# A change to a kernel

A Trainium2 kernel in raw Bass for eight cores. Each change is traced through the code before it is run; then its result is given, and at the end why.

## The inputs

From the reference program:

~~~python
D_MODEL = 2048
BATCH = 4
SEQ = 2048
DEPTH = 1
DEC_BATCH = 128
DEC_SEQ = 4
D_A = D_MODEL // 2
D_B = D_MODEL - D_A
DK = 128
H_A = D_A // DK
DV = D_A // H_A
CONV_W = 3
N_META = 16
CHUNK = 64
D_FF = -(-8 * D_MODEL // (3 * 256)) * 256
ALPHA = (2 * DEPTH) ** 0.25
BETA = (8 * DEPTH) ** -0.25
LN_EPS = 1e-5
RMS_EPS = 1e-6
N_IN = 2 * H_A * DK + 2 * H_A * DV + 3 * D_B
def setup_inputs(seed: int = 0) -> dict:
    key = jax.random.key(seed)
    ks = jax.random.split(key, 24)
    nrm = lambda i, shape: jax.random.normal(ks[i], shape, jnp.float32)
    col_scale = jnp.concatenate([
        jnp.ones((2 * H_A * DK,)),
        jnp.full((H_A * DV,), BETA),
        jnp.ones((H_A * DV + 2 * D_B,)),
        jnp.full((D_B,), BETA),
    ]).astype(jnp.float32)
    return {
        "x_prompt": nrm(0, (BATCH, SEQ, D_MODEL)),
        "x_sample": nrm(1, (DEC_BATCH, DEC_SEQ, D_MODEL)),
        "state_hgrn": 0.5 * nrm(2, (DEPTH, DEC_BATCH, H_A, DK, DV)),
        "state_conv": nrm(3, (DEPTH, DEC_BATCH, CONV_W - 1, D_B)),
        "meta_tokens": nrm(4, (N_META, D_MODEL)),
        "ln0_g": 1.0 + 0.02 * nrm(5, (D_MODEL,)),
        "ln0_b": 0.02 * nrm(6, (D_MODEL,)),
        "w_in": nrm(7, (DEPTH, D_MODEL, N_IN)) * D_MODEL ** -0.5 * col_scale,
        "b_f": 0.1 * nrm(8, (DEPTH, H_A * DK)),
        "lb_param": 0.1 * nrm(9, (DEPTH + 1, H_A * DK)),
        "gnorm_g": 1.0 + 0.02 * nrm(10, (DEPTH, H_A * DV)),
        "conv_w": nrm(11, (DEPTH, CONV_W, D_B)) * CONV_W ** -0.5,
        "w_o": nrm(12, (DEPTH, D_MODEL, D_MODEL)) * D_MODEL ** -0.5 * BETA,
        "ln1_g": 1.0 + 0.02 * nrm(13, (DEPTH, D_MODEL)),
        "ln1_b": 0.02 * nrm(14, (DEPTH, D_MODEL)),
        "w_gate": nrm(15, (DEPTH, D_MODEL, D_FF)) * D_MODEL ** -0.5,
        "w_up": nrm(16, (DEPTH, D_MODEL, D_FF)) * D_MODEL ** -0.5,
        "w_down": nrm(17, (DEPTH, D_FF, D_MODEL)) * D_FF ** -0.5 * BETA,
        "ln2_g": 1.0 + 0.02 * nrm(18, (DEPTH, D_MODEL)),
        "ln2_b": 0.02 * nrm(19, (DEPTH, D_MODEL)),
    }
~~~

## The kernel

This version passes the check below. Parts that the changes do not touch are left out, as marked.

~~~python
import os
import numpy as np
from contextlib import ExitStack
import concourse.bass as bass
import concourse.mybir as mybir
from concourse.bass_utils import run_bass_kernel_spmd
F32 = mybir.dt.float32
BF16 = mybir.dt.bfloat16
AF = mybir.ActivationFunctionType
ALU = mybir.AluOpType
D = 2048
KC = 16
NH = 8
DFF = 5632
NIN = 7168
ALPHA = 2.0 ** 0.25
LN_EPS = 1e-5
RMS_EPS = 1e-6
TO = 1090
OC = 2
SC = 1026
TP = 1040
NSLOT = 3
SLOTW = 4096
OWN_GROUPS = [(0, 512), (512, 1024), (1024, 1090)]
PRE_GROUPS = [(0, 512), (512, 1024), (1024, 1040)]
H_GROUPS = [(2, 365), (365, 728), (728, 1090)]
OWN_TILES = [(OC + 128 * j, 128) for j in range(8)] + [(SC, 64)]
# ... lines 29 to 52 left out
class Sig:
    def __init__(self, sem, keys, step=1):
        self.sem = sem
        self.at = {k: step * (i + 1) for i, k in enumerate(keys)}
    def part(self, first, n):
        p = Sig(self.sem, ())
        p.at = {i: self.at[first + i] for i in range(n)}
        return p
def ffn_steps():
    steps = [("gu", 0, 0), ("gu", 0, 1)]
    for g in range(1, NFG):
# ... lines 64 to 66 left out
        steps.append(("gu", g, 1))
    steps.append(("dn", NFG - 1, 0))
    return steps
# ... lines 70 to 81 stand in the diff
        units.append(("col", 256, "w_in", 1024 + 256 * u))
    for u in range(4):
        units.append(("col", 256, "w_in", 2048 + 256 * u))
    for H in range(2):
# ... lines 86 to 93 left out
        for j in range(4 * H, 4 * H + 4):
            units.append(("col", 128, "w_in", 5120 + 128 * j))
            units.append(("col", 128, "w_in", 6144 + 128 * j))
            units.append(("col", 128, "w_in", 4096 + 128 * j))
    for n in range(8):
# ... lines 99 to 106 stand in the diff
                    units.append(("row", 2048, "w_down", 512 * gg + 256 * v))
    return units
UNITS = weight_units()
U_V = 4
# ... lines 111 to 126 stand in the diff
def build_nc():
    nc = bass.Bass("TRN2", target_bir_lowering=False)
    def din(name, shape):
        return nc.dram_tensor(name, shape, F32, kind="ExternalInput").ap()
    def dout(name, shape):
        return nc.dram_tensor(name, shape, F32, kind="ExternalOutput").ap()
# ... lines 133 to 135 left out
    w_gate = din("w_gate", [D, DFF]); w_up = din("w_up", [D, DFF]); w_down = din("w_down", [DFF, D])
    ln0_g = din("ln0_g", [D]); ln0_b = din("ln0_b", [D]); ln1_g = din("ln1_g", [D]); ln1_b = din("ln1_b", [D])
# ... lines 138 to 143 left out
    mats = {"w_in": w_in, "w_o": w_o, "w_gate": w_gate, "w_up": w_up, "w_down": w_down}
    es = ExitStack()
    with es:
        def sb(name, shape, dt=F32):
            return es.enter_context(nc.sbuf_tensor(name, shape, dt))
        arA = sb("arA", [128, KC * TO], BF16)
        arB = sb("arB", [128, KC * TO], BF16)
        NC_W = 17564
        arC = sb("arC", [128, NC_W], F32)
# ... lines 153 to 155 left out
        Sf = sb("Sf", [128, NH, 128], F32)
        Sb = sb("Sb", [128, NH, 128], BF16)
        cst = sb("cst", [128, NCONST], F32)
        identb = sb("identb", [128, 128], BF16)
# ... lines 160 to 163 left out
        lp = sb("lp", [128, 2, NH], F32)
        C1o = sb("C1o", [128, NH, 8], F32); C2o = sb("C2o", [128, NH, 8], F32)
        C1p = sb("C1p", [128, NH, 9], F32); C2p = sb("C2p", [128, NH, 9], F32)
# ... lines 167 to 172 stand in the diff
        ps = es.enter_context(nc.psum_tensor("ps", [128, 8, 512], F32))
        psb = ps[:].bitcast(BF16)
        xnT_pre = arA[:, 0:KC * TP].rearrange("p (k t) -> p k t", k=KC)
        aT = arA[:].rearrange("p (k t) -> p k t", k=KC)
        xnT = arB[:].rearrange("p (k t) -> p k t", k=KC)
        hT = xnT
# ... lines 179 to 194 left out
        resid = [arC[:, 2048 * j:2048 * (j + 1)] for j in range(8)] + [rsamp[:]]
        Sin = [misc[:, 512 * i:512 * (i + 1)].rearrange("p (h v) -> p h v", h=4) for i in range(4)]
        Sjb = [misc[:, 2048 + 256 * i:2048 + 256 * (i + 1)].bitcast(BF16).rearrange("p (h v) -> p h v", h=4) for i in range(4)]
        lnA = misc[:, 0:2048]; lnB = misc[:, 2048:4096]
# ... lines 199 to 204 stand in the diff
        gsq = misc[:, 3584:4096]
        gon = misc[:, 4096:4608]
# ... lines 207 to 225 left out
        noml = cols[:, 56:64]
        g0c = cols[:, 64:80]; b0c = cols[:, 80:96]; g1c = cols[:, 96:112]; b1c = cols[:, 112:128]
# ... lines 228 to 237 stand in the diff
        def sem(name):
            return es.enter_context(nc.semaphore(name))
        def sig(name, keys, step=1):
            return Sig(sem(name), list(keys), step)
# ... lines 242 to 246 left out
        bar = sem("bar")
        ld_cst = sem("ld_cst"); ld_vec = sem("ld_vec"); ld_sc = sem("ld_sc")
        vec_t = sem("vec_t"); vec_c = sem("vec_c"); lb_d = sem("lb_d"); lb_a = sem("lb_a"); omlf_d = sem("omlf_d")
        cols_d = sem("cols_d"); masks = sem("masks"); sct_t = sem("sct_t"); sct_a = sem("sct_a"); sf0 = sem("sf0")
        ld_x = [sem("ld_x%d" % i) for i in range(4)]
# ... lines 252 to 258 stand in the diff
        pv_fm = sig("pv_fm", range(18)); pv_ev = sig("pv_ev", range(18))
        ps_t = sig("ps_t", range(9)); ps_ka = sig("ps_ka", range(9)); ps_kv = sig("ps_kv", range(9))
        ps_tm = sig("ps_tm", range(9)); ps_S = sig("ps_S", range(9))
# ... lines 262 to 275 left out
        a_rs = sig("a_rs", gla9); a_on = sig("a_on", gla9); a_out = sig("a_out", gla9)
        a_si = sig("a_si", range(2)); a_ks = sig("a_ks", range(2))
        st_sp = sem("st_sp")
# ... lines 279 to 291 stand in the diff
        ld_s3 = [sem("ld_s3%d" % i) for i in range(4)]; st_s3 = [sem("st_s3%d" % i) for i in range(4)]; st_y2 = [sem("st_y2%d" % i) for i in range(2)]
        u_km = sig("u_km", range(16)); u_kv = sig("u_kv", range(16)); u_de = sig("u_de", range(16)); u_S = sig("u_S", range(16))
        y_bn = ln_bn.part(NLN + 9, 9); y_mv = ln_mv.part(NLN + 9, 9); y_lg = ln_lg.part(NLN + 9, 9); y_rs = ln_rs.part(NLN + 9, 9)
        y_nb = ln_nb.part(NLN + 9, 9); y_xn = ln_xn.part(NLN + 9, 10); y_g = n_gs.part(9, 10); y_b = n_bs.part(9, 8)
        st_y = sem("st_y")
        unit_done = {}
# ... lines 298 to 300 left out
        for H in range(2):
            for i in range(4):
# ... lines 303 to 306 left out
                unit_done[U_H[H] + 14 + 3 * i] = (b_fm, 4 * H + i)
            for i in range(2):
# ... lines 309 to 315 stand in the diff
            ffn_unit[(kind, g, half)] = u
            if kind == "gu":
# ... lines 318 to 322 left out
            u += n
        def barrier(e, k):
# ... lines 325 to 331 stand in the diff
        def tensor_program(e):
            def fm(wv, cb, xT, groups, banks):
# ... lines 334 to 346 left out
            def ln_transposes(src, R, b0):
                ins = None
                for kb in range(KC):
                    ins = e.transpose(out=ps[:, b0 + kb // 4, (kb % 4) * 128:(kb % 4) * 128 + R],
                                      in_=src[:R, kb * 128:(kb + 1) * 128], identity=ident[:R, :R])
                return ins
            def ln0_T(t):
# ... lines 354 to 358 left out
                ln_transposes(xst[ln_slot(t)], LN_ROWS[t], ln_bank(t)).then_inc(ln_T.sem)
            e.wait_ge(ld_cst, 16)
            e.wait_ge(ld_vec, 128)
            e.transpose(out=ps[:, 1, 0:120], in_=vecs[0:120, :], identity=ident[:120, :120]).then_inc(vec_t)
# ... lines 363 to 372 left out
            for h in range(NH):
                u = h // 2
                w_wait(e, u)
                if h > 0:
                    e.wait_ge(pz_sg.sem, pz_sg.at[h - 1])
                fm(unit_view(u), 128 * (h % 2), xnT_pre, PRE_GROUPS, [0, 1, 2]).then_inc(pz_fm.sem)
# ... lines 379 to 383 left out
            for half in range(2):
                for ti, (c0, R) in enumerate(PRE_TILES):
                    n = 9 * half + ti
                    if ti == 0:
                        w_wait(e, U_V + 2 * half)
                        w_wait(e, U_V + 2 * half + 1)
                    if n >= 3:
                        e.wait_ge(pv_ev.sem, pv_ev.at[n - 3])
                    v_tile([unit_view(U_V + 2 * half), unit_view(U_V + 2 * half + 1)], xnT_pre, c0, R, n % 3).then_inc(pv_fm.sem)
# ... lines 393 to 489 left out
            for H in range(2):
                b = U_H[H]
                for i in range(4):
                    h = 4 * H + i
                    w_wait(e, b + 2 * i)
# ... lines 495 to 499 left out
                    fm(unit_view(b + 2 * i), 0, xnT, OWN_GROUPS, [0, 1, 2]).then_inc(z_fm.sem)
                    w_wait(e, b + 2 * i + 1)
                    if i > 0:
                        e.wait_ge(q_si.sem, q_si.at[(h - 1, 1)])
                    fm(unit_view(b + 2 * i + 1), 0, xnT, OWN_GROUPS, [3, 4, 5]).then_inc(q_fm.sem)
                w_wait(e, b + 8)
                w_wait(e, b + 9)
                for ti, (c0, R) in enumerate(OWN_TILES):
                    if ti >= 2:
                        e.wait_ge(v_ev.sem, v_ev.at[(H, ti - 2)])
                    v_tile([unit_view(b + 8), unit_view(b + 9)], xnT, c0, R, 6 + ti % 2).then_inc(v_fm.sem)
                for i in range(4):
                    h = 4 * H + i
                    if i % 2 == 0:
                        w_wait(e, b + 10 + i // 2)
# ... lines 515 to 520 left out
                    fm(unit_view(b + 10 + i // 2), 128 * (i % 2), xnT, OWN_GROUPS, [0, 1, 2] if i % 2 == 0 else [3, 4, 5]).then_inc(g_fm.sem)
# ... lines 522 to 524 left out
                for jj in range(4):
                    j = 4 * H + jj
                    w_wait(e, b + 12 + 3 * jj)
                    if jj > 0:
                        e.wait_ge(b_y.sem, b_y.at[j - 1])
                    fm(unit_view(b + 12 + 3 * jj), 0, xnT, OWN_GROUPS, [0, 1, 2]).then_inc(c_fm.sem)
                    gla_piece(H, 3 * jj + 1)
                    w_wait(e, b + 13 + 3 * jj)
                    e.wait_ge(c_ev.sem, c_ev.at[j])
                    fm(unit_view(b + 13 + 3 * jj), 0, xnT, OWN_GROUPS, [0, 1, 2]).then_inc(x_fm.sem)
                    gla_piece(H, 3 * jj + 2)
                    w_wait(e, b + 14 + 3 * jj)
                    e.wait_ge(x_u.sem, x_u.at[j])
                    fm(unit_view(b + 14 + 3 * jj), 0, xnT, OWN_GROUPS, [0, 1, 2]).then_inc(b_fm.sem)
# ... lines 539 to 544 left out
            e.wait_ge(a_out.sem, a_out.at[(1, 8)])
            for j in range(8):
# ... lines 547 to 571 stand in the diff
                    e.wait_ge(u_S.sem, u_S.at[j - 1])
                for h in range(NH):
                    ins = e.matmul(ps[:, 6 + h // 4, (h % 4) * 128:(h % 4 + 1) * 128], lhsT=km3[:64, h, :],
                                   rhs=vs_all[:64, h * 128:(h + 1) * 128], start=True, stop=True)
# ... lines 576 to 599 stand in the diff
                chunks = [(g - 1, kc) for kc in range(4)] if last else []
                chunks += [(g, kc) for kc in range(4)]
                for i in range(len(chunks) // 2):
                    w_wait(e, ud + i)
                e.wait_ge(f_ac.sem, f_ac.at[12 * g + 11])
                for x in range(36):
# ... lines 606 to 615 stand in the diff
                        ins = e.matmul(ps[:R, dn_bank(m), :], lhsT=actT[gg % 2][:, kc, c0:c0 + R],
                                       rhs=unit_view(ud + i // 2)[:, i % 2, 512 * n:512 * (n + 1)],
# ... lines 618 to 624 left out
        def scalar_program(e):
            def act(out, in_, func, scale=1.0, bias=0.0):
                return e.activation(out=out, in_=in_, func=func, bias=bias, scale=scale)
            def rstd(sm, mv, R, mv_sig, lg_sig, rs_sig, t):
                e.wait_ge(mv_sig.sem, mv_sig.at[t])
                act(sm[:R, 2:3], mv[:R, 1:2], AF.Ln, bias=LN_EPS).then_inc(lg_sig.sem)
                e.wait_ge(lg_sig.sem, lg_sig.at[t])
                act(sm[:R, 0:1], sm[:R, 2:3], AF.Exp, scale=-0.5).then_inc(rs_sig.sem)
            def ln0_norm(t):
# ... lines 634 to 637 left out
                act(xt[:R], xt[:R], AF.Identity, scale=sm_[q][:R, 0:1], bias=sm_[q][:R, 1:2]).then_inc(ln_xn.sem)
            def ln_evac(dstT, pieces, b0, gc, bc):
                ins = None
                for kb in range(KC):
                    if (kb // 4) % 2 == 0:
                        for (r0, nr, c0) in pieces:
                            o = (kb % 4) * 128 + r0
                            ins = act(dstT[:, kb, c0:c0 + nr], ps[:, b0 + kb // 4, o:o + nr], AF.Identity,
                                      scale=gc[:, kb:kb + 1], bias=bc[:, kb:kb + 1])
                return ins
            def ln0_evac(t):
                e.wait_ge(ln_T.sem, ln_T.at[t])
                ln_evac(xnT_pre if t < 9 else xnT, ln_pieces(t), ln_bank(t), g0c, b0c).then_inc(ln_ea.sem)
# ... lines 651 to 662 left out
            act(scT.rearrange("p j s -> p (j s)"), ps[:, 0, 0:256], AF.Copy).then_inc(sct_a)
# ... lines 664 to 669 left out
            for h in range(NH):
# ... lines 671 to 681 left out
                act(tt[1][:, 16:TP], tt[0][:, 16:TP], AF.Ln, scale=nomlf[:, h:h + 1], bias=1.0).then_inc(pz_ln.sem)
# ... lines 683 to 762 left out
            def samp_copy(H, j):
                sl, n = j % 4, 16 * H + j
                e.wait_ge(ld_si[sl], 16 * (n // 4 + 1))
                if n >= 4:
                    e.wait_ge(si_o.sem, n - 3)
                act(Sjb[sl], Sin[sl], AF.Copy).then_inc(si_b.sem)
# ... lines 769 to 794 left out
            for H in range(2):
                for i in range(4):
                    head(H, i)
                for ti, (c0, R) in enumerate(OWN_TILES):
                    e.wait_ge(v_fm.sem, v_fm.at[(H, ti)])
                    act(v_tok[:R, ti, 0:512], ps[:R, 6 + ti % 2, 0:512], AF.Copy).then_inc(v_ev.sem)
# ... lines 801 to 808 left out
                for jj in range(4):
# ... lines 810 to 820 left out
                    act(ulast_s[:, j, :].rearrange("p (s t) -> p s t", t=2),
                        tt[2][:, 0:96].rearrange("p (s t) -> p s t", t=6)[:, :, 4:6], AF.Copy).then_inc(x_ul.sem)
                    gla_piece(H, 3 * jj + 3)
            e.wait_ge(f_t1, 1)
            act(cout2, ps[:2, 0:2, :].rearrange("p b c -> p (b c)"), AF.Copy).then_inc(f_c1)
            e.wait_ge(f_t2, 1)
            act(cout, ps[:32, 2:4, :].rearrange("p b c -> p (b c)"), AF.Copy).then_inc(f_c2)
            barrier(e, 2)
# ... lines 829 to 853 stand in the diff
                e.wait_ge(y_rs.sem, y_rs.at[t])
                act(sm_[q][:R, 1:2], sm_[q][:R, 3:4], AF.Copy, scale=sm_[q][:R, 0:1]).then_inc(y_nb.sem)
                e.wait_ge(y_nb.sem, y_nb.at[t])
                for a0, a1 in LN2_PARTS[t]:
                    act(resid[t][:R, a0:a1], resid[t][:R, a0:a1], AF.Identity,
                        scale=sm_[q][:R, 0:1], bias=sm_[q][:R, 1:2]).then_inc(y_xn.sem)
        def vector_program(e):
            def tensor(out, in0, in1, op):
                return e.tensor_tensor(out=out, in0=in0, in1=in1, op=op)
            def scalar(out, in0, s1, op0, s2=None, op1=None):
                if op1 is None:
                    return e.tensor_scalar(out=out, in0=in0, scalar1=s1, scalar2=None, op0=op0)
                return e.tensor_scalar(out=out, in0=in0, scalar1=s1, scalar2=s2, op0=op0, op1=op1)
            def fused(out, in0, s, in1, op0, op1):
                return e.scalar_tensor_tensor(out=out, in0=in0, scalar=s, in1=in1, op0=op0, op1=op1)
            def stats(src, R, q, t, bn_sig, mv_sig):
                for i in range(4):
                    ins = e.bn_stats(out=stt_[q][:R, i, :], in_=src[:R, i * 512:(i + 1) * 512])
                ins.then_inc(bn_sig.sem)
                e.wait_ge(bn_sig.sem, bn_sig.at[t])
                e.bn_aggr(out=mv_[q][:R, :], in_=stt_[q][:R].rearrange("p a b -> p (a b)")).then_inc(mv_sig.sem)
            def neg_mean(R, q, t, mv_sig, rs_sig, nb_sig):
                e.wait_ge(mv_sig.sem, mv_sig.at[t])
                e.wait_ge(rs_sig.sem, rs_sig.at[t])
                fused(sm_[q][:R, 1:2], mv_[q][:R, 0:1], -1.0, sm_[q][:R, 0:1], ALU.mult, ALU.mult).then_inc(nb_sig.sem)
            def ln0_stats(t):
                q, R = t % 4, LN_ROWS[t]
                e.wait_ge(ld_x[ln_slot(t)], 16 * (len(ln_prev_in_slot(t)) + 1))
                stats(xst[ln_slot(t)], R, q, t, ln_bn, ln_mv)
# ... lines 883 to 889 stand in the diff
                    if (kb // 4) % 2 == 1:
                        for (r0, nr, c0) in pieces:
                            o = (kb % 4) * 128 + r0
                            ins = scalar(dstT[:, kb, c0:c0 + nr], ps[:, b0 + kb // 4, o:o + nr], gc[:, kb:kb + 1], ALU.mult,
                                         s2=bc[:, kb:kb + 1], op1=ALU.add)
                return ins
            def ln0_evac(t):
                e.wait_ge(ln_T.sem, ln_T.at[t])
                ln_evac(xnT_pre if t < 9 else xnT, ln_pieces(t), ln_bank(t), g0c, b0c).then_inc(ln_ed.sem)
# ... lines 899 to 913 left out
            e.memset(Sf[:], 0.0).then_inc(sf0)
# ... lines 915 to 925 left out
            for h in range(NH):
# ... lines 927 to 932 left out
                e.tensor_tensor_scan(out=tt[2][:, 0:TP], data0=mask_pre[:, :], data1=tt[1][:, 0:TP],
                                     initial=0.0, op0=ALU.mult, op1=ALU.add).then_inc(pz_b.sem)
# ... lines 935 to 941 left out
                fused(ka_pre[:, h, 16:TP], tt[0][:, 16:TP], omlf[:, h:h + 1], tt[3][:, 16:TP], ALU.mult, ALU.mult).then_inc(pz_ka.sem)
# ... lines 943 to 1041 left out
            for H in range(2):
# ... lines 1043 to 1050 left out
                for jj in range(4):
# ... lines 1052 to 1070 left out
                    fused(cv[:, 0:1024], U[:, 1:1025], cw[:, j, 1:2], cv[:, 0:1024], ALU.mult, ALU.add).then_inc(x_t2.sem)
# ... lines 1072 to 1075 left out
                    fused(cvs, Us[:, :, 1:5], cw[:, j, 1:2], cvs, ALU.mult, ALU.add).then_inc(x_s1.sem)
                    e.wait_ge(x_s1.sem, x_s1.at[j])
                    fused(cvs, Us[:, :, 0:4], cw[:, j, 0:1], cvs, ALU.mult, ALU.add).then_inc(x_cv.sem)
# ... lines 1079 to 1081 left out
                    tensor(aT[:, 8 + j, OC + 510:OC + 1022], ps[:, 1, 0:512], cv[:, 510:1022], ALU.mult)
                    tensor(aT[:, 8 + j, OC + 1022:OC + 1024], ps[:, 2, 0:2], cv[:, 1022:1024], ALU.mult)
# ... lines 1084 to 1150 stand in the diff
                return e.bn_stats(out=stt_[t % 4][:R, n, :], in_=resid[t][:R, n * 512:(n + 1) * 512])
            def ln2_gain(t):
                R = OWN_TILES[t][1]
                for i, (a0, a1) in enumerate(LN2_PARTS[t]):
                    e.wait_ge(y_xn.sem, y_xn.at[t + i])
                    tensor(resid[t][:R, a0:a1], resid[t][:R, a0:a1], lnA[:R, a0:a1], ALU.mult).then_inc(y_g.sem)
            def down(g):
                if g > 0:
                    e.wait_ge(f_ad.sem, f_ad.at[dn_first(g) - 1])
# ... lines 1160 to 1162 left out
            def down_last():
                first = dn_first(NFG - 1)
                e.wait_ge(f_ad.sem, f_ad.at[first - 1])
                e.wait_ge(ld_A, 48)
                for t in range(9):
# ... lines 1168 to 1176 left out
                    e.bn_aggr(out=mv_[q][:R, :], in_=stt_[q][:R].rearrange("p a b -> p (a b)")).then_inc(y_ag.sem)
                    e.wait_ge(y_ag.sem, y_ag.at[t])
                    scalar(sm_[q][:R, 3:4], mv_[q][:R, 0:1], -1.0, ALU.mult).then_inc(y_mv.sem)
                ln2_gain(8)
                e.wait_ge(ld_B, 48)
                for i, (a0, a1) in enumerate(LN2_PARTS[8]):
                    e.wait_ge(y_g.sem, y_g.at[8 + i])
                    tensor(resid[8][:64, a0:a1], resid[8][:64, a0:a1], lnB[:64, a0:a1], ALU.add).then_inc(y_bl.sem)
# ... lines 1185 to 1190 left out
                    down_last()
        def gpsimd_program(e):
# ... lines 1193 to 1204 stand in the diff
            e.wait_ge(masks, 2)
            e.memset(mask_own[:, OC:OC + 1024].rearrange("p (c t) -> p c t", t=128)[:, :, 0:1], 0.0)
            e.memset(mask_own[:, SC:SC + 64].rearrange("p (c t) -> p c t", t=4)[:, :, 0:1], 0.0)
# ... lines 1208 to 1221 stand in the diff
                e.tensor_tensor(out=resid[t][:R], in0=resid[t][:R], in1=lnB[:R], op=ALU.add).then_inc(y_b.sem)
        def sync_program(e):
            for t in range(NLN):
                before = ln_prev_in_slot(t)
                if before:
                    e.wait_ge(ln_T.sem, ln_T.at[before[-1]])
                e.dma_start(out=xst[ln_slot(t)][:LN_ROWS[t]], in_=xsrc[t]).then_inc(ld_x[ln_slot(t)], 16)
            barrier(e, 1)
            for H in range(2):
                for j in range(16):
# ... lines 1232 to 1234 left out
                    if j == 4:
                        e.wait_ge(a_S.sem, a_S.at[(H, 7)])
                        e.dma_start(out=s_p[4 * H:4 * H + 4].rearrange("h k v -> k h v"), in_=Sf[:, 4 * H:4 * H + 4, :]).then_inc(st_sp, 16)
# ... lines 1238 to 1240 left out
            e.wait_ge(f_c2, 1)
            e.dma_start(out=c_s, in_=cout).then_inc(st_c, 16)
# ... lines 1243 to 1258 stand in the diff
                        e.wait_ge(st_s3[j % 4], 16 * (j // 4))
                    e.dma_start(out=Sin3[j % 4], in_=sh[j].rearrange("h k v -> k h v")).then_inc(ld_s3[j % 4], 16)
# ... lines 1261 to 1265 left out
            e.dma_start(out=lnA, in_=ln2_g.partition_broadcast(128)).then_inc(ld_A, 16)
            e.dma_start(out=lnB, in_=ln2_b.partition_broadcast(128)).then_inc(ld_B, 16)
            for t in range(8):
                e.wait_ge(y_b.sem, y_b.at[t])
                e.dma_start(out=ydst[t], in_=resid[t]).then_inc(st_y, 16)
            for i, (a0, a1) in enumerate(LN2_PARTS[8]):
                e.wait_ge(y_bl.sem, y_bl.at[i])
                e.dma_start(out=y_samp[:, a0:a1], in_=resid[8][:64, a0:a1]).then_inc(st_y2[i], 16)
# ... lines 1274 to 1341 left out
    R = res.results
# ... lines 1343 to 1358 left out
~~~

## The check

Each version is built for the chip and then run in the instruction-level simulator with its race detector on. The run must end, and the outputs must be finite and agree with the reference within bounds. A version can fail by a data race, a semaphore race, a deadlock, NaN or inf, wrong values, a read of memory that it has not written, or a refusal by the build. The simulator fills memory that was never written with NaN and refuses most reads of bytes that still belong to an earlier tile.

## Change 1, to the kernel above

~~~diff
--- before.py
+++ after.py
@@ -70,12 +70,19 @@
 FFN_STEPS = ffn_steps()
 LN2_PARTS = [[(0, 2048)]] * 8 + [[(0, 1024), (1024, 2048)]]
 N_DN = 36 * (NFG - 1)
+DN_WIDE = 108
+LN1_READY = {0: 2, 2: 5, 4: 8}
+SAMP_STEPS = [13 + 2 * j for j in range(16)]
 def dn_first(g):
     return 36 * g if g < NFG - 1 else 36 * (NFG - 2)
 def dn_tile(x, last):
     return (x % 4, x // 4) if last else (x // 9, x % 9)
+def wo_bank(m):
+    return m % 8 if m < 27 else m % 4
+def gu_block(x):
+    return x // 2, x % 2
 def dn_bank(m):
-    return 4 + m % 2 if m < 72 else 4 + m % 4
+    return 4 + m % 2 if m < DN_WIDE else 4 + m % 4
 def weight_units():
     units = []
     for u in range(4):
@@ -99,8 +106,12 @@
         units.append(("col", 256, "w_o", 256 * n))
     for kind, g, u in FFN_STEPS:
         if kind == "gu":
-            units.append(("col", 256, "w_gate", 512 * g + 256 * u))
-            units.append(("col", 256, "w_up", 512 * g + 256 * u))
+            if g == 0 and u == 0:
+                units.append(("pair", 128, "", 0))
+                units.append(("pair", 128, "", 128))
+            else:
+                units.append(("col", 256, "w_gate", 512 * g + 256 * u))
+                units.append(("col", 256, "w_up", 512 * g + 256 * u))
         else:
             for gg in ([g] if g < NFG - 1 else [NFG - 2, NFG - 1]):
                 for v in range(2):
@@ -111,16 +122,22 @@
 U_H = [8, 32]
 U_WO = 56
 U_F = 64
-U_GROWN = 66
-GROWN_ORDER = [3, 4, 0, 1, 2]
+U_GROWN = 65
+WO_SLOTS = [2, 0, 1, 5, 6, 7, 2, 0]
+GROWN_ORDER = [3, 4, 2, 0, 1]
 def unit_slot(u):
-    return u % NSLOT if u < U_GROWN else GROWN_ORDER[(u - U_GROWN) % 5]
+    if u < U_WO:
+        return u % NSLOT
+    if u < U_F:
+        return WO_SLOTS[u - U_WO]
+    return 1 if u < U_GROWN else GROWN_ORDER[(u - U_GROWN) % 5]
 def unit_uses():
-    fills, last, out = {}, {}, []
+    value, last, out = {}, {}, []
     for u in range(len(UNITS)):
         s = unit_slot(u)
-        out.append((fills.get(s, 0), last.get(s)))
-        fills[s] = fills.get(s, 0) + 1
+        before = value.get(s, 0)
+        value[s] = before + (32 if UNITS[u][0] == "pair" else 16)
+        out.append((value[s], last.get(s)))
         last[s] = u
     return out
 UNIT_USES = unit_uses()
@@ -167,6 +184,7 @@
         C2s = sb("C2s", [128, NH, 16], F32)
         mvs = sb("mvs", [128, 9, 2], F32)
         stt_ = [sb("stt%d" % i, [128, 4, 6], F32) for i in range(4)]
+        stn = sb("stn", [128, 9, 4, 6], F32)
         mv_ = [sb("mv%d" % i, [128, 2], F32) for i in range(4)]
         sm_ = [sb("sm%d" % i, [128, 4], F32) for i in range(4)]
         ulast = sb("ulast", [128, 8, 2], F32)
@@ -199,6 +217,7 @@
         sgt = [misc[:, 4096:4608], misc[:, 4608:5120]]
         actT = [arA[:, 4 * TO * i:4 * TO * (i + 1)].rearrange("p (k t) -> p k t", k=4) for i in range(2)]
         Sin3 = [misc[:, 1024 * i:1024 * (i + 1)].rearrange("p (h v) -> p h v", h=NH) for i in range(4)]
+        hb = [arC[:, 16384:17408].bitcast(BF16), Sf[:].rearrange("p h v -> p (h v)").bitcast(BF16)]
         km3 = Sf[:].rearrange("p h v -> p (h v)")[:, 0:512].bitcast(BF16).rearrange("p (h k) -> p h k", h=NH)
         ks_all = mask_pre[:, 0:1024].rearrange("p (h k) -> p h k", h=NH)
         vecs = misc[:, 3584:3712]
@@ -228,10 +247,13 @@
         bfr = cols[:, 128:136]
         nomlf = cols[:, 136:144]
         slot_mem = [slots[:, i, :] for i in range(NSLOT)] + \
-                   [arA[:, 8 * TO + i * SLOTW:8 * TO + (i + 1) * SLOTW] for i in range(2)]
+                   [arA[:, 8 * TO + i * SLOTW:8 * TO + (i + 1) * SLOTW] for i in range(2)] + \
+                   [arB[:, i * SLOTW:(i + 1) * SLOTW] for i in range(3)]
         def unit_view(u):
             kind, width, _, _ = UNITS[u]
             flat = slot_mem[unit_slot(u)]
+            if kind == "pair":
+                return flat.rearrange("p (m k c) -> p m k c", m=2, k=KC)
             if kind == "col":
                 return flat[:, 0:KC * width].rearrange("p (k c) -> p k c", k=KC)
             return flat.rearrange("p (k c) -> p k c", k=2)
@@ -252,7 +274,7 @@
         ln_bn = sig("ln_bn", range(NLN + 18)); ln_mv = sig("ln_mv", range(NLN + 18)); ln_lg = sig("ln_lg", range(NLN + 18))
         ln_rs = sig("ln_rs", range(NLN + 18)); ln_nb = sig("ln_nb", range(NLN + 18)); ln_xn = sig("ln_xn", range(NLN + 19))
         ln_T = sig("ln_T", range(NLN)); ln_ea = sig("ln_ea", range(NLN)); ln_ed = sig("ln_ed", range(NLN))
-        w_ld = [sem("w_ld%d" % i) for i in range(5)]
+        w_ld = [sem("w_ld%d" % i) for i in range(8)]
         pz_fm = sig("pz_fm", heads); pz_sg = sig("pz_sg", heads); pz_ln = sig("pz_ln", heads)
         pz_b = sig("pz_b", heads); pz_d = sig("pz_d", heads); pz_e = sig("pz_e", heads)
         pz_ka = sig("pz_ka", heads); pz_c = sig("pz_c", heads)
@@ -279,13 +301,13 @@
         ld_si = [sem("ld_si%d" % i) for i in range(4)]
         si_b = sig("si_b", samp); si_o = sig("si_o", samp)
         f_t1 = sem("f_t1"); f_c1 = sem("f_c1"); f_t2 = sem("f_t2"); f_c2 = sem("f_c2"); st_c = sem("st_c")
-        ld_A = sem("ld_A"); ld_B = sem("ld_B"); ln_sc = sig("ln_sc", range(2))
+        ld_A = sem("ld_A"); ld_B = sem("ld_B"); ln_sc = sem("ln_sc")
         ld_r = [sem("ld_r%d" % i) for i in range(9)]
         r_n = sig("r_n", range(9)); r_g = sig("r_g", range(9)); r_b = sig("r_b", range(9))
-        wo_fm = sig("wo_fm", range(72)); wo_ad = sig("wo_ad", range(72))
+        wo_fm = sig("wo_fm", range(36)); wo_ad = sig("wo_ad", range(36))
         n_bn = ln_bn.part(NLN, 9); n_mv = ln_mv.part(NLN, 9); n_lg = ln_lg.part(NLN, 9); n_rs = ln_rs.part(NLN, 9)
         n_nb = ln_nb.part(NLN, 9); n_xn = ln_xn.part(NLN, 9); n_T = sig("n_T", range(9)); n_ea = sig("n_ea", range(9))
-        n_ed = sig("n_ed", range(9)); n_gs = sig("n_gs", range(19)); n_bs = sig("n_bs", range(17)); y_bl = sig("y_bl", range(2)); y_ag = sig("y_ag", range(9)); n_g = n_gs.part(0, 9); n_b = n_bs.part(0, 9)
+        n_bf = sig("n_bf", range(9)); n_gs = sig("n_gs", range(19)); n_bs = sig("n_bs", range(17)); y_bl = sig("y_bl", range(2)); ln_ag = sig("ln_ag", range(18)); n_ag = ln_ag.part(0, 9); y_ag = ln_ag.part(9, 9); n_g = n_gs.part(0, 9); n_b = n_bs.part(0, 9)
         gu = range(12 * NFG); dn = range(N_DN)
         f_gu = sig("f_gu", gu); f_sg = sig("f_sg", gu); f_ac = sig("f_ac", gu)
         f_dn = sig("f_dn", dn); f_ad = sig("f_ad", dn)
@@ -309,7 +331,7 @@
                 unit_done[U_H[H] + 8 + i] = (v_fm, (H, 8))
                 unit_done[U_H[H] + 10 + i] = (g_fm, 4 * H + 2 * i + 1)
         for n in range(8):
-            unit_done[U_WO + n] = (wo_fm, 9 * n + 8)
+            unit_done[U_WO + n] = (wo_fm, 9 * (n // 2) + 8)
         ffn_unit = {}
         u = U_F
         for kind, g, half in FFN_STEPS:
@@ -325,7 +347,7 @@
             e.drain().then_inc(bar, 1)
             e.wait_ge(bar, 4 * k)
         def w_wait(e, u):
-            e.wait_ge(w_ld[unit_slot(u)], 16 * (UNIT_USES[u][0] + 1))
+            e.wait_ge(w_ld[unit_slot(u)], UNIT_USES[u][0])
         xsrc = [xp[c0:c0 + R, :] for c0, R in PRE_TILES] + [xo[128 * j:128 * (j + 1), :] for j in range(8)] + [xs[:, :]]
         rsrc = [xo[128 * j:128 * (j + 1), :] for j in range(8)] + [xs[0:64, :]]
         ydst = [y_own[128 * j:128 * (j + 1), :] for j in range(8)] + [y_samp[:, :]]
@@ -547,25 +569,34 @@
                 ins = e.transpose(out=ps[:32, 2 + j // 4, (j % 4) * 128:(j % 4 + 1) * 128], in_=ulast_s[:, j, :], identity=ident)
             ins.then_inc(f_t2)
             barrier(e, 2)
-            for n in range(8):
-                w_wait(e, U_WO + n)
-                wv = unit_view(U_WO + n)
+            def ln1_T(t):
+                c0, R = OWN_TILES[t]
+                b0 = 4 + 2 * (t % 2)
+                e.wait_ge(n_b.sem, n_b.at[t])
+                if t >= 2:
+                    e.wait_ge(n_ea.sem, n_ea.at[t - 2])
+                for kb in range(KC):
+                    ins = e.transpose(out=psb[:, b0 + kb // 8, (kb % 8) * 128:(kb % 8) * 128 + R],
+                                      in_=hb[t % 2][:R, kb * 128:(kb + 1) * 128], identity=identb[:R, :R])
+                ins.then_inc(n_T.sem)
+            for n in range(4):
+                w_wait(e, U_WO + 2 * n)
+                w_wait(e, U_WO + 2 * n + 1)
                 for t, (c0, R) in enumerate(OWN_TILES):
                     m = 9 * n + t
-                    if m >= 4:
-                        e.wait_ge(wo_ad.sem, wo_ad.at[m - 4])
-                    for k in range(KC):
-                        ins = e.matmul(ps[:R, m % 4, 0:256], lhsT=aT[:, k, c0:c0 + R], rhs=wv[:, k, 0:256],
-                                       start=(k == 0), stop=(k == KC - 1))
+                    if m >= 27:
+                        e.wait_ge(wo_ad.sem, wo_ad.at[m - 4 if m >= 31 else 26])
+                    elif m >= 8:
+                        e.wait_ge(wo_ad.sem, wo_ad.at[m - 8])
+                    for u in range(2):
+                        wv = unit_view(U_WO + 2 * n + u)
+                        for k in range(KC):
+                            ins = e.matmul(ps[:R, wo_bank(m), 256 * u:256 * (u + 1)], lhsT=aT[:, k, c0:c0 + R], rhs=wv[:, k, :],
+                                           start=(k == 0), stop=(k == KC - 1))
                     ins.then_inc(wo_fm.sem)
-            e.wait_ge(wo_ad.sem, wo_ad.at[71])
-            for t, (c0, R) in enumerate(OWN_TILES):
-                e.wait_ge(n_xn.sem, n_xn.at[t])
-                if t >= 2:
-                    e.wait_ge(n_ea.sem, n_ea.at[t - 2])
-                    e.wait_ge(n_ed.sem, n_ed.at[t - 2])
-                ln_transposes(resid[t], R, 4 * (t % 2)).then_inc(n_T.sem)
-            barrier(e, 3)
+                    if n == 3 and t >= 4:
+                        ln1_T(t - 4)
+            e.wait_ge(wo_ad.sem, wo_ad.at[35])
             def samp_kv(j):
                 e.wait_ge(u_km.sem, u_km.at[j])
                 if j > 0:
@@ -576,24 +607,37 @@
                 ins.then_inc(u_kv.sem)
             def gate_up(g, u):
                 ug = ffn_unit[("gu", g, u)]
-                w_wait(e, ug)
-                w_wait(e, ug + 1)
-                gw, uw = unit_view(ug), unit_view(ug + 1)
-                for bb in range(2):
-                    for gi, (c0, c1) in enumerate(H_GROUPS):
-                        m = 12 * g + 6 * u + 3 * bb + gi
-                        gb = 2 * (m % 2)
-                        if m >= 2:
-                            e.wait_ge(f_ac.sem, f_ac.at[m - 2])
-                        for k in range(KC):
-                            e.matmul(ps[:, gb, 0:c1 - c0], lhsT=gw[:, k, 128 * bb:128 * (bb + 1)], rhs=hT[:, k, c0:c1],
-                                     start=(k == 0), stop=(k == KC - 1))
-                        for k in range(KC):
-                            ins = e.matmul(ps[:, gb + 1, 0:c1 - c0], lhsT=uw[:, k, 128 * bb:128 * (bb + 1)], rhs=hT[:, k, c0:c1],
-                                           start=(k == 0), stop=(k == KC - 1))
-                        ins.then_inc(f_gu.sem)
-                        if m % 2 == 0 and m < 32:
-                            samp_kv(m // 2)
+                pair = UNITS[ug][0] == "pair"
+                for x in range(6):
+                    gi, bb = gu_block(x)
+                    c0, c1 = H_GROUPS[gi]
+                    m = 12 * g + 6 * u + x
+                    gb = 2 * (m % 2)
+                    if pair:
+                        if x < 2:
+                            w_wait(e, ug + bb)
+                        gw, uw = unit_view(ug + bb)[:, 0], unit_view(ug + bb)[:, 1]
+                    else:
+                        if x == 0:
+                            w_wait(e, ug)
+                            w_wait(e, ug + 1)
+                        gw, uw = unit_view(ug)[:, :, 128 * bb:128 * (bb + 1)], unit_view(ug + 1)[:, :, 128 * bb:128 * (bb + 1)]
+                    if m in LN1_READY:
+                        e.wait_ge(n_ea.sem, n_ea.at[LN1_READY[m]])
+                    if m >= 2:
+                        e.wait_ge(f_ac.sem, f_ac.at[m - 2])
+                    for k in range(KC):
+                        e.matmul(ps[:, gb, 0:c1 - c0], lhsT=gw[:, k, :], rhs=hT[:, k, c0:c1],
+                                 start=(k == 0), stop=(k == KC - 1))
+                    for k in range(KC):
+                        ins = e.matmul(ps[:, gb + 1, 0:c1 - c0], lhsT=uw[:, k, :], rhs=hT[:, k, c0:c1],
+                                       start=(k == 0), stop=(k == KC - 1))
+                    ins.then_inc(f_gu.sem)
+                    if m < 2:
+                        ln1_T(5 + 2 * m)
+                        ln1_T(6 + 2 * m)
+                    if m in SAMP_STEPS:
+                        samp_kv(SAMP_STEPS.index(m))
             def down(g):
                 last = g == NFG - 1
                 ud = ffn_unit[("dn", g, 0)]
@@ -606,10 +650,10 @@
                     m = dn_first(g) + x
                     n, t = dn_tile(x, last)
                     c0, R = OWN_TILES[t]
-                    if m == 74:
+                    if m == DN_WIDE + 2:
                         e.wait_ge(u_S.sem, u_S.at[15])
                     if m >= 4:
-                        e.wait_ge(f_ad.sem, f_ad.at[m - 2 if m < 74 else m - 4])
+                        e.wait_ge(f_ad.sem, f_ad.at[m - 2 if m < DN_WIDE + 2 else m - 4])
                     elif m >= 2:
                         e.wait_ge(f_ad.sem, f_ad.at[m - 2])
                     for i, (gg, kc) in enumerate(chunks):
@@ -829,25 +873,35 @@
             for t, (c0, R) in enumerate(OWN_TILES):
                 e.wait_ge(ld_r[t], 16)
                 act(resid[t][:R], resid[t][:R], AF.Identity, scale=mvs[:R, t, 0:1], bias=mvs[:R, t, 1:2]).then_inc(r_n.sem)
-            for t in range(10):
-                if t < 9:
-                    q, R = t % 4, OWN_TILES[t][1]
-                    rstd(sm_[q], mv_[q], R, n_mv, n_lg, n_rs, t)
-                    e.wait_ge(n_nb.sem, n_nb.at[t])
-                    act(resid[t][:R], resid[t][:R], AF.Identity, scale=sm_[q][:R, 0:1], bias=sm_[q][:R, 1:2]).then_inc(n_xn.sem)
-                if t > 0:
-                    c0, R = OWN_TILES[t - 1]
-                    e.wait_ge(n_T.sem, n_T.at[t - 1])
-                    ln_evac(hT, [(0, R, c0)], 4 * ((t - 1) % 2), g1c, b1c).then_inc(n_ea.sem)
-            barrier(e, 3)
+            def ln1_evac(t):
+                c0, R = OWN_TILES[t]
+                b0 = 4 + 2 * (t % 2)
+                e.wait_ge(n_T.sem, n_T.at[t])
+                for i in range(2):
+                    ins = act(hT[:, 8 * i:8 * i + 8, c0:c0 + R],
+                              psb[:, b0 + i, :].rearrange("p (k t) -> p k t", t=128)[:, :, 0:R], AF.Copy)
+                ins.then_inc(n_ea.sem)
+            for t in range(9):
+                q, R = t % 4, OWN_TILES[t][1]
+                rstd(sm_[q], mv_[q], R, n_mv, n_lg, n_rs, t)
+                e.wait_ge(n_rs.sem, n_rs.at[t])
+                act(sm_[q][:R, 1:2], sm_[q][:R, 3:4], AF.Copy, scale=sm_[q][:R, 0:1]).then_inc(n_nb.sem)
+                e.wait_ge(n_nb.sem, n_nb.at[t])
+                act(resid[t][:R], resid[t][:R], AF.Identity, scale=sm_[q][:R, 0:1], bias=sm_[q][:R, 1:2]).then_inc(n_xn.sem)
+                if t >= 4:
+                    ln1_evac(t - 4)
             def silu_gate(m):
-                n = H_GROUPS[m % 3][1] - H_GROUPS[m % 3][0]
+                c0, c1 = H_GROUPS[gu_block(m % 6)[0]]
+                n = c1 - c0
                 e.wait_ge(f_gu.sem, f_gu.at[m])
                 if m >= 2:
                     e.wait_ge(f_ac.sem, f_ac.at[m - 2])
                 act(sgt[m % 2][:, 0:n], ps[:, 0 if m % 2 == 0 else 2, 0:n], AF.Silu).then_inc(f_sg.sem)
             for m in range(12 * NFG):
                 silu_gate(m)
+                if m < 2:
+                    ln1_evac(5 + 2 * m)
+                    ln1_evac(6 + 2 * m)
             for t in range(9):
                 q, R = t % 4, OWN_TILES[t][1]
                 rstd(sm_[q], mv_[q], R, y_mv, y_lg, y_rs, t)
@@ -883,7 +937,7 @@
                 neg_mean(R, q, t, ln_mv, ln_rs, ln_nb)
                 if t >= 9:
                     e.wait_ge(ln_nb.sem, ln_nb.at[t])
-                    e.tensor_copy(out=mvs[:R, t - 9, :], in_=sm_[q][:R, 0:2])
+                    scalar(mvs[:R, t - 9, :], sm_[q][:R, 0:2], ALPHA, ALU.mult)
             def ln_evac(dstT, pieces, b0, gc, bc):
                 ins = None
                 for kb in range(KC):
@@ -1084,67 +1138,86 @@
                     tensor(aT[:, 8 + j, SC:SC + 64], ps[:, 2, 2:66], cv[:, 1024:1088], ALU.mult).then_inc(b_y.sem)
                     gla_piece(H, 3 * jj + 3)
             barrier(e, 2)
-            def scale_ln(k):
-                e.wait_ge(ld_A, 16 * (k + 1))
-                scalar(lnA, lnA, ALPHA, ALU.mult)
-                e.wait_ge(ld_B, 16 * (k + 1))
-                scalar(lnB, lnB, ALPHA, ALU.mult).then_inc(ln_sc.sem)
-            scale_ln(0)
-            e.wait_ge(ln_sc.sem, ln_sc.at[0])
+            def wo_add(m):
+                n, t = m // 9, m % 9
+                R = OWN_TILES[t][1]
+                rs = resid[t][:R, 512 * n:512 * (n + 1)]
+                e.wait_ge(wo_fm.sem, wo_fm.at[m])
+                if n == 0:
+                    e.wait_ge(r_b.sem, r_b.at[t])
+                tensor(rs, rs, ps[:R, wo_bank(m), :], ALU.add).then_inc(wo_ad.sem)
+            def wo_stats(m):
+                n, t = m // 9, m % 9
+                R = OWN_TILES[t][1]
+                e.wait_ge(wo_ad.sem, wo_ad.at[m])
+                return e.bn_stats(out=stn[:R, t, n, :], in_=resid[t][:R, 512 * n:512 * (n + 1)])
+            def ln1_gain(t):
+                R = OWN_TILES[t][1]
+                e.wait_ge(n_xn.sem, n_xn.at[t])
+                tensor(resid[t][:R], resid[t][:R], lnA[:R], ALU.mult).then_inc(n_g.sem)
+            e.wait_ge(ld_B, 16)
+            scalar(lnB, lnB, ALPHA, ALU.mult).then_inc(ln_sc)
+            e.wait_ge(ld_A, 16)
             for t, (c0, R) in enumerate(OWN_TILES):
                 rt = resid[t]
                 e.wait_ge(r_n.sem, r_n.at[t])
                 tensor(rt[:R], rt[:R], lnA[:R], ALU.mult).then_inc(r_g.sem)
-                e.wait_ge(r_g.sem, r_g.at[t])
-                tensor(rt[:R], rt[:R], lnB[:R], ALU.add).then_inc(r_b.sem)
-            scale_ln(1)
-            e.wait_ge(r_b.sem, r_b.at[8])
-            for m in range(72):
-                n, t = m // 9, m % 9
-                R = OWN_TILES[t][1]
-                rs = resid[t][:R, 256 * n:256 * (n + 1)]
-                e.wait_ge(wo_fm.sem, wo_fm.at[m])
-                tensor(rs, rs, ps[:R, m % 4, 0:256], ALU.add).then_inc(wo_ad.sem)
-            e.wait_ge(ln_sc.sem, ln_sc.at[1])
-            for t in range(10):
-                if t < 9:
-                    q, R = t % 4, OWN_TILES[t][1]
-                    e.wait_ge(wo_ad.sem, wo_ad.at[63 + t])
-                    stats(resid[t], R, q, t, n_bn, n_mv)
-                    neg_mean(R, q, t, n_mv, n_rs, n_nb)
+                if t >= 3:
+                    wo_add(t - 3)
+            for m in range(6, 27):
+                wo_add(m)
+                wo_stats(m - 6)
+            for m in range(21, 27):
+                wo_stats(m)
+            e.wait_ge(ld_A, 32)
+            for t, (c0, R) in enumerate(OWN_TILES):
+                q = t % 4
+                wo_add(27 + t)
+                wo_stats(27 + t).then_inc(n_bn.sem)
                 if t > 0:
-                    c0, R = OWN_TILES[t - 1]
-                    rt = resid[t - 1]
-                    e.wait_ge(n_T.sem, n_T.at[t - 1])
-                    ln_evac(hT, [(0, R, c0)], 4 * ((t - 1) % 2), g1c, b1c).then_inc(n_ed.sem)
-                    tensor(rt[:R], rt[:R], lnA[:R], ALU.mult).then_inc(n_g.sem)
-            barrier(e, 3)
-            def samp_state(j):
+                    ln1_gain(t - 1)
+                e.wait_ge(n_bn.sem, n_bn.at[t])
+                e.bn_aggr(out=mv_[q][:R, :], in_=stn[:R, t].rearrange("p a b -> p (a b)")).then_inc(n_ag.sem)
+                e.wait_ge(n_ag.sem, n_ag.at[t])
+                scalar(sm_[q][:R, 3:4], mv_[q][:R, 0:1], -1.0, ALU.mult).then_inc(n_mv.sem)
+            ln1_gain(8)
+            def samp_scale(j):
                 sl = j % 4
                 if j > 0:
                     e.wait_ge(u_kv.sem, u_kv.at[j - 1])
                 scalar(km3[:64], ks_all[:64, :, :], sel[:64, j:j + 1], ALU.mult).then_inc(u_km.sem)
                 e.wait_ge(ld_s3[sl], 16 * (j // 4 + 1))
                 tensor(Sin3[sl], Sin3[sl], C2s[:, :, j:j + 1].broadcast_to([128, NH, 128]), ALU.mult).then_inc(u_de.sem)
+            def samp_add(j):
+                sl = j % 4
                 e.wait_ge(u_kv.sem, u_kv.at[j])
                 e.wait_ge(u_de.sem, u_de.at[j])
                 tensor(Sin3[sl], Sin3[sl], ps[:, 6:8, :].rearrange("p b (h v) -> p (b h) v", v=128), ALU.add).then_inc(u_S.sem)
             def gate_up(g, u):
-                for x in range(6 * u, 6 * u + 6):
-                    m = 12 * g + x
-                    c0, c1 = H_GROUPS[m % 3]
+                for x in range(6):
+                    gi, bb = gu_block(x)
+                    c0, c1 = H_GROUPS[gi]
+                    m = 12 * g + 6 * u + x
                     e.wait_ge(f_sg.sem, f_sg.at[m])
-                    if x == 0 and g >= 2:
+                    if x == 0 and u == 0 and g >= 2:
                         e.wait_ge(f_dn.sem, f_dn.at[dn_first(g - 2) + 35])
-                    tensor(actT[g % 2][:, x // 3, c0:c1], sgt[m % 2][:, 0:c1 - c0], ps[:, 2 * (m % 2) + 1, 0:c1 - c0],
+                    tensor(actT[g % 2][:, 2 * u + bb, c0:c1], sgt[m % 2][:, 0:c1 - c0], ps[:, 2 * (m % 2) + 1, 0:c1 - c0],
                            ALU.mult).then_inc(f_ac.sem)
-                    if m % 2 == 0 and m < 32:
-                        samp_state(m // 2)
+                    if m + 1 in SAMP_STEPS:
+                        if m + 1 == SAMP_STEPS[0]:
+                            e.wait_ge(n_T.sem, n_T.at[8])
+                        samp_scale(SAMP_STEPS.index(m + 1))
+                    if m in SAMP_STEPS:
+                        samp_add(SAMP_STEPS.index(m))
             def add_down(m, n, t):
                 R = OWN_TILES[t][1]
                 rs = resid[t][:R, 512 * n:512 * (n + 1)]
                 e.wait_ge(f_dn.sem, f_dn.at[m])
-                tensor(rs, rs, ps[:R, dn_bank(m), :], ALU.add).then_inc(f_ad.sem)
+                if m < 36:
+                    e.wait_ge(n_bf.sem, n_bf.at[t])
+                    fused(rs, rs, ALPHA, ps[:R, dn_bank(m), :], ALU.mult, ALU.add).then_inc(f_ad.sem)
+                else:
+                    tensor(rs, rs, ps[:R, dn_bank(m), :], ALU.add).then_inc(f_ad.sem)
             def ln2_stats(m, n, t):
                 R = OWN_TILES[t][1]
                 e.wait_ge(f_ad.sem, f_ad.at[m])
@@ -1193,12 +1266,26 @@
             def load_units(a, b):
                 for u in range(a, b):
                     kind, width, name, o = UNITS[u]
-                    fills, last = UNIT_USES[u]
+                    last = UNIT_USES[u][1]
                     if last is not None:
                         done, key = unit_done[last]
                         e.wait_ge(done.sem, done.at[key])
+                    if kind == "pair":
+                        for i, name in enumerate(("w_gate", "w_up")):
+                            e.dma_start(out=unit_view(u)[:, i], in_=mats[name][:, o:o + width].rearrange("(k p) c -> p k c", p=128)
+                                        ).then_inc(w_ld[unit_slot(u)], 16)
+                        continue
                     src = mats[name][:, o:o + width] if kind == "col" else mats[name][o:o + 256, :]
                     e.dma_start(out=unit_view(u), in_=src.rearrange("(k p) c -> p k c", p=128)).then_inc(w_ld[unit_slot(u)], 16)
+            def ln1_bias(t):
+                R = OWN_TILES[t][1]
+                e.wait_ge(n_g.sem, n_g.at[t])
+                if t >= 2:
+                    e.wait_ge(n_T.sem, n_T.at[t - 2])
+                e.tensor_tensor(out=hb[t % 2][:R], in0=resid[t][:R], in1=lnB[:R], op=ALU.add).then_inc(n_b.sem)
+            def ln1_resid(t):
+                R = OWN_TILES[t][1]
+                e.tensor_tensor(out=resid[t][:R], in0=resid[t][:R], in1=lnB[:R], op=ALU.add).then_inc(n_bf.sem)
             load_units(0, NSLOT)
             e.memset(mask_own[:], 1.0).then_inc(masks)
             e.memset(mask_pre[:], 1.0).then_inc(masks)
@@ -1208,14 +1295,31 @@
             e.memset(mask_own[:, 0:1], 0.0).then_inc(masks)
             e.memset(mask_pre[:, 16:TP].rearrange("p (c t) -> p c t", t=128)[:, :, 0:1], 0.0)
             e.memset(mask_pre[:, 0:1], 0.0).then_inc(masks)
-            load_units(NSLOT, U_GROWN)
+            load_units(NSLOT, U_WO + 3)
+            e.wait_ge(bar, 8)
+            load_units(U_WO + 3, U_WO + 6)
+            e.wait_ge(ln_sc, 1)
             for t, (c0, R) in enumerate(OWN_TILES):
-                e.wait_ge(n_g.sem, n_g.at[t])
-                if t == 0:
-                    e.wait_ge(ln_sc.sem, ln_sc.at[1])
-                e.tensor_tensor(out=resid[t][:R], in0=resid[t][:R], in1=lnB[:R], op=ALU.add).then_inc(n_b.sem)
-            e.wait_ge(bar, 12)
-            load_units(U_GROWN, len(UNITS))
+                e.wait_ge(r_g.sem, r_g.at[t])
+                e.tensor_tensor(out=resid[t][:R], in0=resid[t][:R], in1=lnB[:R], op=ALU.add).then_inc(r_b.sem)
+            load_units(U_WO + 6, U_GROWN)
+            e.wait_ge(ld_B, 32)
+            for t in range(5):
+                ln1_bias(t)
+            e.wait_ge(wo_fm.sem, wo_fm.at[35])
+            load_units(U_GROWN, U_GROWN + 2)
+            for t in range(5, 9):
+                ln1_bias(t)
+            load_units(U_GROWN + 2, U_GROWN + 4)
+            for t in range(3):
+                ln1_resid(t)
+            load_units(U_GROWN + 4, U_GROWN + 6)
+            for t in range(3, 6):
+                ln1_resid(t)
+            load_units(U_GROWN + 6, U_GROWN + 7)
+            for t in range(6, 9):
+                ln1_resid(t)
+            load_units(U_GROWN + 7, len(UNITS))
             e.wait_ge(ld_B, 48)
             for t, (c0, R) in enumerate(OWN_TILES[:8]):
                 e.wait_ge(y_g.sem, y_g.at[t])
@@ -1243,16 +1347,17 @@
             e.wait_ge(st_c, 32)
             e.wait_ge(st_sp, 32)
             barrier(e, 2)
-            e.dma_start(out=lnA, in_=ln0_g.partition_broadcast(128)).then_inc(ld_A, 16)
-            e.dma_start(out=lnB, in_=ln0_b.partition_broadcast(128)).then_inc(ld_B, 16)
             for t, (c0, R) in enumerate(OWN_TILES):
                 e.dma_start(out=resid[t][:R], in_=rsrc[t]).then_inc(ld_r[t], 16)
+                if t == 0:
+                    e.dma_start(out=lnA, in_=ln0_g.partition_broadcast(128)).then_inc(ld_A, 16)
+                    e.dma_start(out=lnB, in_=ln0_b.partition_broadcast(128)).then_inc(ld_B, 16)
+            e.wait_ge(r_g.sem, r_g.at[8])
+            e.dma_start(out=lnA, in_=ln1_g.partition_broadcast(128)).then_inc(ld_A, 16)
             e.wait_ge(r_b.sem, r_b.at[8])
-            e.dma_start(out=lnA, in_=ln1_g.partition_broadcast(128)).then_inc(ld_A, 16)
             e.dma_start(out=lnB, in_=ln1_b.partition_broadcast(128)).then_inc(ld_B, 16)
             e.wait_ge(n_g.sem, n_g.at[8])
-            e.wait_ge(n_b.sem, n_b.at[8])
-            barrier(e, 3)
+            e.wait_ge(n_bf.sem, n_bf.at[8])
             for j in range(18):
                 if j < 16:
                     if j >= 4:
~~~

### Trace

1. The diff, hunk by hunk.
 - Helpers: `DN_WIDE`, `LN1_READY`, `SAMP_STEPS`, `wo_bank`, `gu_block`, new `dn_bank`.
 - Units 64 and 65 become "pair" (gate and up, 128 columns each).
 - Slots: `WO_SLOTS`, `U_GROWN` 65, three slots in arB; `unit_uses` now returns semaphore totals.
 - New `stn`; `hb` on arC[16384:17408] and Sf.
 - Semaphores: `ln_sc` plain, 36-entry `wo_fm`/`wo_ad`, `n_bf`, `ln_ag`, eight `w_ld`; `n_ed` gone.
 - Tensor: 512-wide output projection, `ln1_T` from bf16 `hb`, new gate order, moved samp steps, barrier 3 removed.
 - Scalar: `ln1_evac` alone fills hT.
 - Vector: ALPHA moved to mvs, lnB and the first down pass; stats in pieces.
 - GpSimd: loads interleaved with bias adds. Sync: lnA reloaded earlier.

2. Slots. Units 56..63 take slots 2,0,1,5,6,7,2,0. Units 53, 54, 55 held 2,0,1, so `last` is right. Unit 62 replaces 56 and 63 replaces 57, both at `wo_fm` 8; 64 takes slot 1 after 58, at `wo_fm` 17. Then 65→3, 66→4, 67→2, 68→0, 69→1, 70→3, 71→4. `9 * (n // 2) + 8` gives each pair of w_o units its group's last step.

3. Are arB slots 5..7 free? They cover 12288 of 17440 columns of xnT. `e.wait_ge(bar, 8)` puts their loads after all four engines drained at barrier 2. Later hT is written over them by `ln1_evac(0)`, which waits `n_T[0]`; tensor issues that transpose after m=31, past group n=2, which last reads units 60 and 61. The TensorE page states that matmuls complete in program order, so this closes. Slots 3 and 4 (arA 8720..16912) hold aT until `e.wait_ge(wo_fm.sem, wo_fm.at[35])`, which stands before unit 65's load.

4. Pair counts. Two DMAs add 32, and `w_wait` uses the total, so both must land in full. The view is 2·16·128 = 4096 columns, the exact slot. Gate block x has gi=x//2 and bb=x%2; unit 64+bb is read to x=4 or 5. The done-key for FFN units is in a left-out line; the previous units were also read to the half's end.

5. Output projection banks. m<27 uses m%8 and waits `wo_ad[m-8]`. m=27 goes to bank 3; waiting on 26 covers 19. m=28,29,30 (banks 0,1,2) follow 24,25,26, also covered. m=31 waits 27. Each bank holds two column halves: u=0 finishes its 16 k steps before u=1 starts with `start`. Does the second start harm the first? The Trainium skill (PSUM) says it clears bits, not data, and no more accumulation goes to the first half. Closed.

6. `ln1_T` banks 4..7: previous users have m ≤ 23, drained by the wait on 26. Output for kb is bank b0+kb//8, columns (kb%8)*128 in a 1024-element bf16 bank: fits. Widths 128 and 64 are even and dense, so the PSUM page's 2-byte pairing is met. `n_ea[t-2]` guards reuse. In gate, m=0 uses banks 0,1 after `wo_ad[35]`.

7. Does `samp_kv(0)` overwrite unread banks 6,7 of tile 7? `LN1_READY[4]=8` makes tensor wait `n_ea[8]` at m=4, before m=13. km3 reuses hb[1] in Sf: vector waits `n_T[8]` first, past tile 7's transposes.

8. hT readiness: group 0 ends at 365, inside tile 2 (258..386); group 1 at 728, inside tile 5 (642..770); group 2 needs tile 8. The map 2, 5, 8 matches.

9. Deadlock in the interleave. Tensor at t=4 needs `n_b[0]`, from `n_g[0]`, which vector makes at t=1 after `wo_add(28)`; already issued. `ln1_T(2)` after m=33 needs `n_ea[0]`, which scalar reaches at t=4 after n_mv[4], from `wo_add(31)`. `ln1_T(4)` after m=35 needs `n_ea[2]` at scalar t=6, from `wo_add(33)`. In gate, `ln1_T(5)` needs `n_ea[3]`, scalar t=7, and `n_b[5]`, after loads of slots 3 and 4 that have no earlier user. `ln1_T(7)` needs `n_ea[5]`, after `silu_gate(0)`, whose `f_gu[0]` is earlier. All go forward.

10. GpSimd cycle: unit 69 and 70 wait m=5, unit 71 waits m=11, then `ln1_resid(6..8)` gives `n_bf[8]`. Sync then loads Sin3, which vector needs at m=12. Steps 0..11 need no `n_bf`, so no circle.

11. hb writes wait `n_T[t-2]`. resid order: scalar `n_xn`, vector `n_g`, GpSimd bias read, then in-place add, then `n_bf[t]` before `add_down`. The add with bf16 SBUF output uses no PSUM, which is legal for GpSimd.

12. lnA/lnB: vector scales lnB after `ld_B` 16; GpSimd waits `ln_sc`. lnA is reloaded after `r_g[8]`, lnB after `r_b[8]`; readers wait 32. Sin3 overwrites both after `n_g[8]` and `n_bf[8]`.

13. Values: mvs·ALPHA, unscaled lnA and ALPHA·lnB give ALPHA·LN0. LN1 now stays unscaled, and `fused(rs, rs, ALPHA, ...)` runs for m<36, each (n,t) once. hT is the same xn·g+b through bf16.

14. Statistics: `stn` gets slices n=0..3 for each tile: 0..20 in the main loop, 21..26 after, 27+t last. bn_aggr waits `n_bn[t]`. sm and mv slots repeat after four tiles; vector passed `n_xn[t+3]` by then.

15. Down banks: m=108,109 use 4,5; 110 uses 6 and waits `u_S[15]`, made at m=43 in group 3's second half, before those steps. From 110 the m-4 wait matches four banks. Each samp_scale follows step m-1, add follows m, and `u_kv`/`u_S` chain them.

16. Barrier 3 is removed in all four programs. stn adds 864 bytes; the SBUF total cannot be formed. What else sits in arC[16384:17408] is in left-out lines; resid ends at 16384 and hb fits under 17564.

17. The riskiest access is hT written over arB weights while w_o still runs; `n_T` after m=31 closes it. No fault shows in the printed lines; the forecast is a pass, with hidden placement the remaining doubt.

Verdict before the run: it passes the check (chance of passing: 77 in 100).

### Result

The version passed the check. It also gave the right result on a Trainium2 chip.

## Why change 1 passed

A near version deadlocked:

~~~text
DeadlockException: Deadlock detected!
simulate(): machine quiescent with 5 timeline(s) still parked — deadlock:
  Core 0: PE waits for DVE, DVE waits for PE.
  Core 0: PE is stuck at I-8638 (EventSemaphore, just before kernel.py:659): u_S (Sem252) is 15 and must be >= 16. DVE I-16879 (TensorTensor, kernel.py:915) would add 1, but comes 78 instructions after I-16801, where DVE is stuck.
  Core 0: DVE is stuck at I-16801 (EventSemaphore, just before kernel.py:915): f_dn (Sem237) is 74 and must be >= 75. PE I-8643 (Matmult, kernel.py:659) would add 1, but comes 5 instructions after I-8638, where PE is stuck; 285 more instructions would add to it.
[cut]
~~~

From that version to this one:

~~~diff
--- before.py
+++ after.py
@@ -71,4 +71,5 @@
 LN2_PARTS = [[(0, 2048)]] * 8 + [[(0, 1024), (1024, 2048)]]
 N_DN = 36 * (NFG - 1)
+DN_WIDE = 108
 LN1_READY = {0: 2, 2: 5, 4: 8}
 SAMP_STEPS = [13 + 2 * j for j in range(16)]
@@ -82,5 +83,5 @@
     return x // 2, x % 2
 def dn_bank(m):
-    return 4 + m % 2 if m < 72 else 4 + m % 4
+    return 4 + m % 2 if m < DN_WIDE else 4 + m % 4
 def weight_units():
     units = []
@@ -650,8 +651,8 @@
                     n, t = dn_tile(x, last)
                     c0, R = OWN_TILES[t]
-                    if m == 74:
+                    if m == DN_WIDE + 2:
                         e.wait_ge(u_S.sem, u_S.at[15])
                     if m >= 4:
-                        e.wait_ge(f_ad.sem, f_ad.at[m - 2 if m < 74 else m - 4])
+                        e.wait_ge(f_ad.sem, f_ad.at[m - 2 if m < DN_WIDE + 2 else m - 4])
                     elif m >= 2:
                         e.wait_ge(f_ad.sem, f_ad.at[m - 2])
~~~

The near version broke at the hand-over of PSUM banks 6 and 7 from the sample products to the down projection. `SAMP_STEPS` moves the sixteen products to gate steps 13, 15, ..., 43, so `u_S.at[15]` (16) arrives only after gate step 43, in the second half of group 3.

`DN_WIDE = 108` keeps this right. Down steps below 108 stay on banks 4 and 5. Step 110 is the first on bank 6 and waits `u_S.at[15]` there; `dn_first(3)` is 108, so the wait stands in `down(3)`, and later down steps come behind it.

The near version widened at 72 and waited at `if m == 74:`, inside `down(2)` (72 to 107). Its message shows PE at `u_S` 15 of 16: steps 13 to 41 had finished, so group 3's first half was done. DVE had `f_dn` 74 and needed 75, which is step 74. The sixteenth increment lay 78 instructions beyond DVE's wait, so that order put `down(2)` before step 43. Each engine waited for the other.

Before change 1 the samples ran at even steps up to 30, in group 2, and the limit 72 went with that placement. The rule comes from the code's queue order and the message: a wait may not need an increment that sits behind work depending on that wait.

The trace in hindsight. The forecast was right. Step 15 decided it: it names bank 6 at 110, the `u_S[15]` wait there, step 43 as the source, and the m-4 reuse. Recounted: 12288 of 17440 columns in step 3, wo banks 3, 0, 1, 2 in step 5, tiles 258..386 and 642..770 in step 8, 864 bytes in step 16.

Step 15's "before those steps" follows from printed lines: `down(3)` first waits `f_ac.at[12 * g + 11]`, which is gate step 47, and the vector queue issues the last sample add after step 43. In the near version `down(2)` waited only for step 35 there, so nothing put step 43 before it. Steps 4 and 10 rest on left-out `unit_done` entries for FFN units. Step 17 ranked the hT write as riskiest, while the near version's break was at step 15's hand-over.

The pass settles step 16's doubts about space and hidden placement in the simulator; the chip run gave a right result too.

To carry over. When work that shares PSUM banks is moved to later steps, recompute the first step of the other user of those banks, and check on both queues that its wait is met by an increment issued before, not behind, work that needs that step.
